# A change to a kernel

A Trainium2 kernel in raw Bass. Each change is traced through the code before it is run; then its result is given, and at the end why.

## The inputs

From the reference program:

~~~python
D_MODEL = 1024
BATCH = 1
SEQ = 512
DEPTH = 2
CONV_DIM = 512
CONV_WIDTH = 3
RET_HEADS = 4
RET_HEAD_DIM = 128
RET_DIM = RET_HEADS * RET_HEAD_DIM
GLA_HEADS = 4
GLA_KEY_HEAD_DIM = 64
GLA_VAL_HEAD_DIM = 128
GLA_KEY_DIM = GLA_HEADS * GLA_KEY_HEAD_DIM
GLA_VAL_DIM = GLA_HEADS * GLA_VAL_HEAD_DIM
GLA_GATE_RANK = 16
GLA_GATE_TAU = 16.0
N_BRANCHES = 3
CHUNK = 64
D_FF = (((8 * D_MODEL + 2) // 3 + 255) // 256) * 256
ROPE_BASE = 10000.0
EPS = 1e-6
IN_COLS = 3 * CONV_DIM + 4 * RET_DIM + 2 * GLA_KEY_DIM + 2 * GLA_VAL_DIM + GLA_GATE_RANK + N_BRANCHES * D_MODEL
DEPTH_2 = 1
HEAD_DIM = 64
D_MIX = D_MODEL
N_HEADS_A = (D_MIX // 2) // HEAD_DIM
N_KV_A = 2
N_HEADS_B = (D_MIX // 2) // HEAD_DIM
DILATED_CONFIGS = ((128, 1), (512, 4), (2048, 16))
Q_BLOCK = 128
GRID_W = 64
ROPE_THETA = 10000.0
D_FF_2 = 2816
NEG_INF = -1e30
A_Q = N_HEADS_A * HEAD_DIM
A_KV = N_KV_A * HEAD_DIM
B_QKV = N_HEADS_B * HEAD_DIM
QKV_COLS = A_Q + 2 * A_KV + 3 * B_QKV
def setup_inputs(seed=0):
    out = dict(first_inputs(seed))
    for name, value in second_inputs(seed + 1).items():
        if name != "x":
            out[name + "_2"] = value
    return out
def setup_inputs(seed=0):
    import zlib
    import numpy as np
    out = dict(_drawn_inputs(seed))
    spreads = {}
    factors = {'ffn1_pre_g_2': 7.795,
     'ffn1_post_g_2': 8.0,
     'mix_pre_g_2': 4.294,
     'mix_post_g_2': 21.3,
     'q_norm_g_2': 8.0,
     'k_norm_g_2': 8.0,
     'ffn2_pre_g_2': 36.863,
     'ffn2_post_g_2': 51.389}
    for name, (base, spread) in spreads.items():
        noise = np.random.default_rng([zlib.crc32(name.encode()), seed]).standard_normal(out[name].shape)
        drawn = base * np.exp(spread * noise) if base else spread * noise
        out[name] = __import__('jax').numpy.asarray(drawn.astype(out[name].dtype))
    for name, factor in factors.items():
        out[name] = (out[name] * factor).astype(out[name].dtype)
    return out
~~~

## The kernel

This version passes the check below. Parts that the changes do not touch are left out, as marked.

~~~python
import math
from contextlib import ExitStack
import numpy as np
import concourse.bass as bass
from concourse import mybir
F32 = mybir.dt.float32
F32R = mybir.dt.float32r
I32 = mybir.dt.int32
U32 = mybir.dt.uint32
ACT = mybir.ActivationFunctionType
ALU = mybir.AluOpType
AX = mybir.AxisListType
CONSTS = 16 * 4
EXP_LN = "natural_log_exp_and_others"
P = 128
T = 512
TT = T // P
D = 1024
KD = D // P
LAYERS = 2
EPS = 1e-6
CONV, RET, GKEY, GVAL, RANK = 512, 512, 256, 512, 16
HEADS = 4
DFF = 2816
FT = DFF // P
HD = 64
NEG = -1e30
LEVELS = (1, 128, 64, 32, 16, 8, 4, 2, 256, 512)
MASKED = LEVELS[1:8]
HALF = P // 2
Q_IN = 6
Q_S = 4
TH = T // 2
# ... lines 34 to 39 stand in the diff
LAST = len(LEVELS) - 1
CONV_LEVELS = {0: 1, 1: 2, 2: 3, 3: 4, 5: 5, 6: 6, 8: 7, 9: 8, 10: LAST}
BLK = 1024
RING = 4
RAW = 2
AHEAD = RING - 1
N_HEAD = 40
GATE_ST = 6
GATE_BLOCKS = 9
N_GATES = GATE_ST * GATE_BLOCKS
GATE_OUTS = 4 * GATE_ST
N_UP = 4
UP_TURNS = FT // 2
N_DOWN = 12
DOWN_TURNS = 2
DOWN_K = (8, 8, 6)
LEAD = 2
LEAD_F = 2 * LEAD
N_LEAD = N_UP * LEAD
PRODUCTS = 7
PIECES = 4
ST = (FT - LEAD_F) // 2
N_ST = PRODUCTS * ST
ST_FED = 2 * ST
N_FFN = N_LEAD + N_ST + N_DOWN * DOWN_TURNS
FFN_UNFED = N_ST - ST_FED
GATE_UNFED = N_GATES - 2 * GATE_ST
W_HALF = BLK // 2
KH = KD // 2
CONVERT = tuple(range(4, 14)) + (2, 3, 0, 1) + tuple(range(14, FT))
FIRST_DOWN = (4, 5, 6, 7, 2, 3, 0, 1)
N_LAYER = N_HEAD + N_GATES + KD + N_FFN
N_QKV = 18
E_SCORE = 14
COLS_GATE = 6 * BLK
COLS_DOWN = 4 * FT * P
COLS_FFN = FT * 2 * BLK + DOWN_TURNS * COLS_DOWN
COLS_LAYER = N_HEAD * BLK + GATE_ST * COLS_GATE + KD * BLK + COLS_FFN
COLS = LAYERS * COLS_LAYER + 2 * COLS_FFN + (N_QKV + KD) * BLK
OUT_FFN = N_UP * UP_TURNS + 4 * DOWN_TURNS
OUT_LAYER = N_HEAD + GATE_OUTS + KD + OUT_FFN
G_NEXT, G_MIX_POST, G_FFN_PRE, G_FFN_POST = 0, 8, 16, 24
P_CONV, P_RETGN, P_GLAGN, P_BA, P_WGA = 32, 44, 48, 52, 54
N_PAR = P_WGA + KD * RANK
H_FIRST, H_F1POST, H_MPRE, H_MPOST, H_F2PRE, H_F2POST, H_QN, H_KN = 0, 8, 16, 24, 32, 40, 48, 49
N_PAR2 = 50
C_ONES, C_IDENT, C_BD64 = range(3)
N_SQ = 3
def level_keys(n):
    return [f"gla{n}{i}" for i in range(HEADS if n in (0, LAST) else 2)]
class Blocks:
    def __init__(self, quads, s=0, unfed=0):
        self.quads, self.s, self.unfed = quads, s, unfed
    def n(self, p):
        return self.quads * 4 + (self.s + p)
    def slot(self, p):
        return (self.s + p) % RING
    def raw(self, p):
        return (self.s + p - self.unfed) % RAW
    def raw_uses(self, p):
        return self.quads * 2 + (self.s + p - self.unfed) // RAW
    def on(self, p, unfed=0):
        return Blocks(self.quads, self.s + p, self.unfed + unfed)
    def turn(self, j, blocks):
        return Blocks(self.quads + j * (blocks // 4), self.s, self.unfed)
def layer_blocks(li):
    return Blocks(0, li * N_LAYER, li * (GATE_UNFED + FFN_UNFED))
class Outs:
    def __init__(self, quads, s=0):
        self.quads, self.s = quads, s
    def bank(self, e):
        return (self.s + e) % 4
# ... lines 112 to 116 left out
    def __init__(self, sem, per, credit=0):
        self.sem, self.per, self.credit = sem, per, credit
    def upto(self, inst, n):
        return inst * self.per + (self.credit + n)
# ... lines 121 to 123 left out
def side_banks():
    layer = [("pre0", 7), ("tm0", 6), ("ga", 4), ("z0", 7), ("z1", 6)]
    layer += [(key, 4 + i % 4) for i, key in enumerate(k for n in range(len(LEVELS)) for k in level_keys(n))]
# ... lines 127 to 149 left out
def build(nc, dram):
    ctx = ExitStack()
    with ctx:
        top = [(nc.sbuf_base + 127) // 128 * 128]
        def place(name, shape, dt=F32, offset=None):
            size = 4 * math.prod(shape[1:])
            if offset is None:
# ... lines 157 to 201 left out
        ffn_out = place("ffn_out", [P, KD, T], F32, u_hi_at)
# ... lines 203 to 210 left out
        hn_r = region("hn_r", [P, 2, T], 44)
        g_cum = region("g_cum", [P, 2, T], 48)
        g_q = region("g_q", [P, 2, T], 52)
        g_k = region("g_k", [P, 2, T], 56)
        lev_e = region("lev_e", [P, 2, T], 60)
        lev_q = [region("lev_q0", [P, 2, T], 64), region("lev_q1", [P, 2, T], 44)]
        lev_k = [region("lev_k0", [P, 2, T], 68), region("lev_k1", [P, 2, T], 81)]
        r_r = region("r_r", [P, T], 86)
        c_t = region("c_t", [P, T], 72)
        c_z = region("c_z", [P, T + 2], 74)
        c_a = region("c_a", [P, T], 77)
        c_b = region("c_b", [P, T], 79)
        z_b = region("z_b", [P, 2, T], 81)
        rot_in = region("rot_in", [P, 2, T], 48)
        rot_s = region("rot_s", [P, 2, T], 52)
        y_b = region("y_b", [P, HEADS, T], 48)
        y_c = region("y_c", [P, HEADS, T], 56)
        r_q = region("r_q", [P, HEADS, T], 64)
        r_k = region("r_k", [P, HEADS, T], 72)
        r_v = region("r_v", [P, TT, RET], 80)
        ret_mask = region("ret_mask", [P, HEADS, T], 36)
        s_ret = region("s_ret", [P, 2, 1280], 16)
        yc_hi = region("yc_hi", [P, 4, T], 16, F32R)
        yc_lo = region("yc_lo", [P, 4, T], 24, F32R)
        yb_hi = region("yb_hi", [P, 4, T], 32, F32R)
        yb_lo = region("yb_lo", [P, 4, T], 40, F32R)
        mg_f = region("mg_f", [P, KD, T], 48)
        mg_lo = region("mg_lo", [P, KD, T], 48, F32R)
        mg_hi = region("mg_hi", [P, KD, T], 64, F32R)
        gm = region("gm", [P, 3, 2, KD // 2, T // 2], 64, F32R)
        hid_hi = region("hid_hi", [P, FT, T], 0, F32R)
        hid_lo = region("hid_lo", [P, FT, T], 44, F32R)
        hid_f = region("hid_f", [P, FT, T], 44)
        rx = region("rx", [P, 3, BLK], 0)
        cm = region("cm", [P, 4, 2, KH, TH], 12, F32R)
        u_f = region("u_f", [P, KD, T], 52)
        cm_f = region("cm_f", [P, 4, KH, TH], 68)
        sum_s = place("sum_s", [P, BLK], F32, sq_hi_at)
        sum_p = rx[:, 1, :]
        a_q = region("a_q", [P, 4, T], 0)
        a_k = region("a_k", [P, 1, T], 8)
        a_v = region("a_v", [P, TT, P], 10)
        a_lo = region("a_lo", [P, 5, T], 0, F32R)
        a_hi = [region("a_q_hi", [P, 4, T], 36, F32R)[:, j, :] for j in range(4)] + [place("a_k_hi", [P, T], F32R, scratch_at)[:, :]]
        d_lo = region("d_lo", [P, 8, T], 12, F32R)
        d_hi = region("d_hi", [P, 8, T], 52, F32R)
        warm_r = region("warm_r", [P, T], 24, F32R)
        d_q = region("d_q", [P, 4, T], 12)
        d_k = region("d_k", [P, 4, T], 20)
        d_v = region("d_v", [P, TT, T], 28)
        bias = region("bias", [P, TT, T], 44)
        rope_tab = region("rope_tab", [P, 4, T], 44)
        prob = region("prob", [P, 4, T], 68)
        prob_t = region("prob_t", [P, 4, T], 76)
        q_in = region("q_in", [P, Q_IN, T], 68)
        q_s = region("q_s", [P, Q_S, T], 80)
        q_r = S[4]
        v_f = S[1]
        ang = [region(f"ang{i}", [P, T], 26 + 2 * i) for i in range(4)]
        pos_i = region("pos_i", [P, T], 34, I32)
        ones_c = sq_consts[:, C_ONES, :]
        ident_c = sq_consts[:, C_IDENT, :]
        tgate, sq_h = S[0:2], S[2:4]
        z_a = S[0:2]
        gated_s = place("gated_s", [P, 2, 2, T], F32, scratch_at)
        f_s, f_a = S[0:2], S[2:4]
        sq_m = S[0:2]
        ps = [ctx.enter_context(nc.psum_tensor(f"bank{b}", [P, T], F32)) for b in range(8)]
        def sem(name):
            return ctx.enter_context(nc.semaphore(name))
        consts_in = sem("consts_in")
        gains_in = sem("gains_in")
# ... lines 283 to 288 stand in the diff
        warm_set = sem("warm_set")
        raw_in = [sem(f"raw_in{i}") for i in range(RAW)]
        hi_split = sem("hi_split")
        lo_split = sem("lo_split")
        block_done = sem("block_done")
        drained = [sem(f"drained{b}") for b in range(8)]
        filled = [sem(f"filled{b}") for b in range(8)]
        def ev(name, per, credit=0):
            return Event(sem(name), per, credit)
        x_ready = ev("x_ready", 2 * KD)
        u_hi_ev = ev("u_hi_done", 2 * KD)
        u_lo_ev = ev("u_lo_done", 2 * KD)
        sq_done = ev("sq_done", KD)
        acc_done = ev("acc_done", 13)
        r_done = ev("r_done", 3)
        out_sq = ev("out_sq", KD + 1)
        t_done = ev("t_done", 2 * (KD - 1))
        half_done = ev("half_done", 1)
        late_out = ev("late_out", 1)
        first_out = ev("first_out", 1)
        values_out = ev("values_out", 2 * (TT - 1))
        par_done = ev("par_done", 1)
        wa_split = ev("wa_split", 2)
        ga_hi = ev("ga_hi", 2)
        ga_lo = ev("ga_lo", 1)
        zeroed = ev("zeroed", 6)
        ga_split = ev("ga_split", 2)
        z_abs = ev("z_abs", 2)
        z_exp = ev("z_exp", 2)
        z_ln = ev("z_ln", 2)
        z_log = ev("z_log", 2)
        cum_done = ev("cum_done", 2)
        lev_d = ev("lev_d", LAST)
        lev_x = ev("lev_x", LAST)
        lev_qk = ev("lev_qk", LAST)
        r_squared = ev("r_squared", 1)
        conv_t = ev("conv_t", 4)
        conv_a = ev("conv_a", 12)
        conv_y = ev("conv_y", 4)
        y_hi = ev("y_hi", 12)
        y_lo = ev("y_lo", 12)
        rot_c = ev("rot_c", 8)
        rot_y = ev("rot_y", 8)
        rot_z = ev("rot_z", 8)
        rot_moved = [sem(f"rot_moved{i}") for i in range(2)]
        rv_sum = ev("rv_sum", 4)
        rv_cent = ev("rv_cent", 4)
        hn_sq = ev("hn_sq", 8)
        hn_hi = ev("hn_hi", 8)
        hn_lo = ev("hn_lo", 8)
        hn_rr = ev("hn_rr", 8)
        hn_y = ev("hn_y", 8)
        silu_g = ev("silu_g", 8)
        y_gated = ev("y_gated", 8)
        spilled = sem("spilled")
        x_back = sem("x_back")
        mix_x = ev("mix_x", KD)
        mix_sum = ev("mix_sum", 4)
        mix_hi = ev("mix_hi", 4)
        mix_lo = ev("mix_lo", 4)
        gate_extra_in = [sem(f"gate_extra_in{i}") for i in range(2)]
        branch_in = sem("branch_in")
        gate_sum = ev("gate_sum", 4 * GATE_ST)
        gate_fork = ev("gate_fork", 4 * GATE_ST)
        gate_right = ev("gate_right", GATE_ST)
        gate_sig = ev("gate_sig", 2 * GATE_ST)
        branch_half = ev("branch_half", 2 * GATE_ST)
        branch_free = [ev(f"branch_free{i}", GATE_ST) for i in range(4)]
        merged = ev("merged", 2 * KD)
        mg_hi_ev = ev("mg_hi_done", KD)
        mg_lo_ev = ev("mg_lo_done", KD)
        silu_f = ev("silu_f", LEAD_F)
# ... lines 361 to 387 left out
        def side(key, li=None):
            b, n = side_table[key]
            return Use(ps[b], drained[b], filled[b], n if li is None else li * side_per[b] + n)
# ... lines 391 to 405 left out
        def pe_block(pe, bl, p, ou, e, in_hi, in_lo, k0=0, kn=KD, first=True, last=True, each_k=None, order=None):
# ... lines 407 to 410 left out
            order = range(kn) if order is None else order
            for k in order:
                if each_k is not None:
# ... lines 414 to 418 left out
        def pe_values(pe, bl, p, ou, e, meanwhile=None):
            for q in range(4):
                s = bl.slot(p + q)
                pe.wait_ge(lo_split, bl.n(p + q) + (RAW + 1))
                for t in range(TT):
                    if q == 0:
                        pe.wait_ge(drained[ou.bank(e + t)], ou.uses(e + t) + 1)
                    if q == 3 and t == TT - 1 and meanwhile is not None:
# ... lines 427 to 462 left out
        def pe_sums_half(pe, key, s, hf, paired, li=None):
# ... lines 464 to 477 left out
        def pe_first(pe, bl, ou, s, sums_b):
# ... lines 479 to 485 left out
            def add(i, hf, ks):
                cols, b = token_half(hf), bl.slot(i)
                if hf == 0 and K_ORDER[0] in ks:
# ... lines 489 to 491 left out
                for k in ks:
                    pe.wait_ge(u_lo_ev.sem, u_lo_ev.upto(s, hf * KD + K_ORDER.index(k) + 1))
                    w = slice(k * P, (k + 1) * P)
                    mm = three(to[:, cols], w_hi[:, b, w], w_lo[:, b, w], u_hi[:, k, cols], u_lo[:, k, cols],
                               k == K_ORDER[0], k == K_ORDER[-1])
                    if beside and i == 0 and hf == 0 and k == K_ORDER[0]:
                        mm.then_inc(drained[ou.bank(0)], 1)
                    if hf == 1 and k == K_ORDER[-1]:
                        mm.then_inc(block_done, 1)
            for k in K_ORDER[:4]:
                for i in range(2):
                    add(i, 0, (k,))
            add(2, 0, K_ORDER[:4])
            sums_b()
            for k in K_ORDER[4:]:
                for i in range(3):
                    add(i, 0, (k,))
            for k in K_ORDER:
                for i in range(3):
                    add(i, 1, (k,))
        def pe_down_end(pe, bl, p, ou, e, key, s, li=None):
            for hf in range(2):
# ... lines 514 to 518 left out
                for q, kn in enumerate(DOWN_K):
# ... lines 520 to 551 left out
        def pe_turn_r(pe, key, s, li=None):
            use = side(key, li)
            pe.wait_ge(use.drained, use.n + 1)
            pe.wait_ge(r_done.sem, r_done.upto(s, 1))
# ... lines 556 to 566 left out
        def act_pre(act, s, gains, hf, a=0, b=KD):
            cols = token_half(hf)
            for i in range(a, b):
                k = K_ORDER[i]
                act.wait_ge(x_ready.sem, x_ready.upto(s, hf * KD + i + 1))
# ... lines 572 to 574 left out
        def act_first(act, gains, tiles):
            for k in tiles:
                act.wait_ge(x_ready.sem, x_ready.upto(0, k + 1))
# ... lines 578 to 580 left out
        def act_rsqrt(act, key, li=None, f=None):
# ... lines 582 to 584 left out
            if f is None:
# ... lines 586 to 590 left out
            nc.scalar.activation(r[:, :], r[:, :], ACT.Exp, scale=-0.5).then_inc(r_done.sem, 1)
        def act_rsqrt_half(act, key, hf, li=None, half=False, eps=EPS):
# ... lines 593 to 598 left out
            nc.scalar.activation(r[:, cols], r[:, cols], ACT.Exp, scale=-0.5).then_inc(r_done.sem, 1)
        def act_join_ffn(act, s, f, bl, ou, key, li, half, gains):
            p = 3 * KD
            if gains is not None:
# ... lines 603 to 607 left out
            if gains is not None:
                act_split(act, bl, p + 1)
                act_pre(act, s + 1, gains, 0, 0, 2)
                act_split(act, bl, p + 2)
                act_pre(act, s + 1, gains, 0, 2, 4)
            act.wait_ge(block_done, bl.n(p - 1) + (RING + 1))
            nc.scalar.activation(sq_m[1][:, TH:T], ps[LATE_BANK][:, 0:TH], ACT.Square).then_inc(out_sq.sem, 1)
            if gains is not None:
                act_pre(act, s + 1, gains, 0, 4, KD)
            act_rsqrt_half(act, key, 1, li, half, 0.0)
            if gains is not None:
                act_split(act, bl, p + 3)
                act_pre(act, s + 1, gains, 1)
        def act_join_mix(act, s, bl, p, ou, e, key, li, gains):
            act_split(act, bl, p + KD + 1)
            act.wait_ge(half_done.sem, half_done.upto(s, 1))
            act.wait_ge(acc_done.sem, acc_done.upto(s, 11))
            nc.scalar.activation(sq_m[0][:, :], ps[ou.bank(e + KD - 2)][:, :], ACT.Square).then_inc(out_sq.sem, 2)
            act_rsqrt_half(act, key, 0, li)
            act_pre(act, s + 1, gains, 0, 0, 1)
            act_split(act, bl, p + KD + 2)
            act_pre(act, s + 1, gains, 0, 1, 4)
            act.wait_ge(block_done, bl.n(p + KD - 1) + (RING + 1))
            act.wait_ge(acc_done.sem, acc_done.upto(s, 13))
            nc.scalar.activation(sq_m[1][:, :], ps[ou.bank(e + KD - 1)][:, :], ACT.Square).then_inc(out_sq.sem, 1)
            act_pre(act, s + 1, gains, 0, 4, KD)
            act_rsqrt_half(act, key, 1, li)
            act_split(act, bl, p + KD + 3)
            act_pre(act, s + 1, gains, 1)
        def act_r_tm(act, key, li=None):
            use = side(key, li)
            act.wait_ge(use.filled, use.n + 1)
            nc.scalar.activation(r_tm[:, :], use.mem[:, 0:T:P], ACT.Copy).then_inc(use.drained, 1)
            src = side(key, li)
            act.wait_ge(src.drained, src.n + 2)
        def dve_low(dve, s, gains, hf, i):
            cols, k = token_half(hf), K_ORDER[i]
            dve.wait_ge(u_hi_ev.sem, u_hi_ev.upto(s, hf * KD + i + 1))
            nc.vector.scalar_tensor_tensor(u_lo[:, k, cols], x[:, k, cols], gains[:, k:k + 1],
                                           u_hi[:, k, cols].bitcast(F32), ALU.mult, ALU.subtract).then_inc(u_lo_ev.sem, 1)
        def dve_first(dve, gains, k):
            dve.wait_ge(u_hi_ev.sem, u_hi_ev.upto(0, k + 1))
            nc.vector.scalar_tensor_tensor(u_lo[:, k, :], x[:, k, :], gains[:, k:k + 1],
                                           u_hi[:, k, :].bitcast(F32), ALU.mult, ALU.subtract).then_inc(u_lo_ev.sem, first_inc(k))
        def dve_squares(dve, s, order=K_ORDER):
            for k in range(1, KD):
                dve.wait_ge(sq_done.sem, sq_done.upto(s, k + 1))
                if k > 1:
                    dve.wait_ge(acc_done.sem, acc_done.upto(s, k - 1))
                nc.vector.tensor_tensor(acc[:, :], sq_x[:, order[0], :] if k == 1 else acc[:, :], sq_x[:, order[k], :],
                                        ALU.add).then_inc(acc_done.sem, 1)
        def act_out(act, s, m, bl, p, ou, e):
            act.wait_ge(block_done, bl.n(p) + (RING + 1))
            if m >= 2:
                act.wait_ge(acc_done.sem, acc_done.upto(s, 7 + max(m - 2, 1)))
            nc.scalar.activation(sq_m[m % 2][:, :], ps[ou.bank(e)][:, :], ACT.Square).then_inc(out_sq.sem, 1)
        def dve_out(dve, s, m, ou, e, gains, out, f=None):
            if m == 1 and f is not None:
                dve.wait_ge(out_sq.sem, out_sq.upto(s, 1))
                nc.vector.tensor_tensor(acc[:, :], acc[:, :], sq_m[0][:, :], ALU.add).then_inc(first_sq.sem, 1)
            if m >= 2:
                dve.wait_ge(out_sq.sem, out_sq.upto(s, m))
                if m > 2:
                    dve.wait_ge(acc_done.sem, acc_done.upto(s, 7 + m - 2))
                elif f is not None:
                    dve.wait_ge(first_sq.sem, first_sq.upto(f, 1))
                nc.vector.tensor_tensor(acc[:, :], sq_m[0][:, :] if m == 2 and f is None else acc[:, :], sq_m[(m - 1) % 2][:, :],
                                        ALU.add).then_inc(acc_done.sem, 1)
            use = result(ou, e)
            dve.wait_ge(out_sq.sem, out_sq.upto(s, m + 1))
            nc.vector.tensor_scalar(out[:, m, :], use.mem[:, :], gains[:, m:m + 1], None, ALU.mult).then_inc(use.drained, 1)
        def dve_last_square(dve, s, n):
            dve.wait_ge(out_sq.sem, out_sq.upto(s, n))
            dve.wait_ge(acc_done.sem, acc_done.upto(s, 7 + n - 2))
# ... lines 682 to 689 stand in the diff
                        ins = nc.vector.scalar_tensor_tensor(out[:, k, cols], bank, gains[:, k:k + 1], r[:, cols], ALU.mult, ALU.mult)
                    else:
                        free = None
                        ins = nc.vector.tensor_tensor(out[:, k, cols], out[:, k, cols], r[:, cols], ALU.mult)
                    if free is None:
                        seen += 1
# ... lines 696 to 702 stand in the diff
                if i >= LAG and next_gains is not None:
                    dve_low(dve, s + 1, next_gains, hf, i - LAG)
                    if i in splits:
                        dve_split(dve, *splits[i])
        def dve_join_ffn(dve, s, f, bl, ou, gains, out, next_gains):
            p, more = 3 * KD, next_gains is not None
            if more:
                dve_split(dve, bl, p)
            dve_last_square(dve, s, KD - 1)
            use = result(ou, KD - 2)
            dve.wait_ge(use.drained, use.n + 2)
            use = result(ou, KD - 1)
            dve.wait_ge(r_done.sem, r_done.upto(s, 2))
            dve_half(dve, s, 0, out, gains, next_gains, {KD - 1: (use.mem[:, 0:TH], use.drained, use.n + 2)},
                     {3: (bl, p + 1), 5: (bl, p + 2)})
            dve.wait_ge(r_done.sem, r_done.upto(s, 3))
            dve_half(dve, s, 1, out, gains, next_gains, {KD - 1: (ps[LATE_BANK][:, 0:TH], late_out.sem, late_out.upto(f, 1))}, {})
            if more:
                dve_split(dve, bl, p + 3)
                dve_squares(dve, s + 1)
        def dve_join_mix(dve, s, bl, p, ou, e, gains, out, next_gains):
            dve_split(dve, bl, p + KD + 1)
            if s % 2 == 0 and s < 4:
                dve.wait_ge(x_back, 16 * (s // 2 + 1))
            dve_last_square(dve, s, KD - 2)
            use = result(ou, e + KD - 3)
            dve.wait_ge(use.drained, use.n + 2)
            for hf in range(2):
                use = result(ou, e + KD - 2 + hf)
                late = {KD - 2: (use.mem[:, 0:TH], None, 0), KD - 1: (use.mem[:, TH:T], use.drained, use.n + 2)}
                dve.wait_ge(r_done.sem, r_done.upto(s, 2 + hf))
                dve_half(dve, s, hf, out, gains, next_gains, late, {5: (bl, p + KD + 2)} if hf == 0 else {})
            dve_split(dve, bl, p + KD + 3)
            dve_squares(dve, s + 1)
        def turn(bl, ou, j, blocks, outs):
            return bl.turn(j, blocks), Outs(ou.quads + j * (outs // 4), ou.s)
        A11, A21, A22, A12 = range(PIECES)
        OUT_A, OUT_B, OUT_C, OUT_D = range(4)
        DEST = (OUT_A, OUT_D, OUT_B, OUT_A, OUT_B, OUT_D, OUT_C)
        BY_GATE, BY_UP = range(2)
        LEFT, RIGHT = slice(0, TH), slice(TH, T)
        N1, MINUS_Z, T3, T4 = range(4)
        def st_piece(bl, f, j, i):
            if i == A21:
                return raw[:, bl.raw(N_LEAD + 1), :], raw_in[bl.raw(N_LEAD + 1)], 16 * (bl.raw_uses(N_LEAD + 1) + j) + 16
            b = (j + {A11: 0, A12: 1, A22: 2}[i]) % 3
            if b == 0:
                return raw[:, bl.raw(N_LEAD), :], raw_in[bl.raw(N_LEAD)], 16 * (bl.raw_uses(N_LEAD) + j) + 16
            return rx[:, 0 if b == 1 else 2, :], extra_in[b - 1], 16 * (f * ST + j) + 16
        def st_weights(bl, f, j, i):
            if i in (1, 5):
                return sum_p
            if i == 2:
                return sum_s[:, :]
            return st_piece(bl, f, j, {0: A11, 3: A12, 4: A21, 6: A22}[i])[0]
        def st_moving(i, k):
            if i == 0:
                return u_hi[:, k, LEFT], u_lo[:, k, LEFT]
            if i == 3:
                return u_hi[:, KH + k, LEFT], u_lo[:, KH + k, LEFT]
            if i == 5:
                return u_hi[:, KH + k, RIGHT], u_lo[:, KH + k, RIGHT]
            c = {1: N1, 2: MINUS_Z, 4: T3, 6: T4}[i]
            return cm[:, c, 0, k, :], cm[:, c, 1, k, :]
        def st_bank(o, which, of):
            return ps[o.bank(of)] if which == BY_GATE else ps[FIRST_BANK + of]
        def st_outs(ou, j):
            return ou.on(N_LEAD + 4 * j)
        def negated(k):
            return k >= LEAD_F and k % 2 == 1
        def pe_strassen(pe, s, f, bl, ou, pre, li):
            src = first_result(s)
# ... lines 775 to 802 left out
        def pe_ffn(pe, s, f, bl, ou, pre, post, li=None, more=True):
# ... lines 804 to 811 left out
            for m in range(KD - 1):
                k0 = 0
                for q, kn in enumerate(DOWN_K):
# ... lines 815 to 824 left out
        def act_ffn(act, s, f, bl, ou, pre, post, gains, li=None, half=False, next_gains=None):
# ... lines 826 to 886 left out
            def silu_21(j):
                use = result(st_outs(ou, j), OUT_C)
                act.wait_ge(use.drained, use.n + 2)
                nc.scalar.activation(S[4][:, RIGHT], S[4][:, RIGHT], ACT.Silu).then_inc(st_silu.sem, 1)
# ... lines 891 to 980 left out
            act_join_ffn(act, s, f, b1, o1, post, li, half, next_gains)
        def dve_ffn(dve, s, f, bl, ou, pre, li, post_gains, next_gains=None):
# ... lines 983 to 994 left out
            def combine(c):
                b11, b12 = u_f[:, 0:KH, LEFT], u_f[:, 0:KH, RIGHT]
                b21, b22 = u_f[:, KH:KD, LEFT], u_f[:, KH:KD, RIGHT]
# ... lines 998 to 1061 left out
            def gate_21(j):
# ... lines 1063 to 1065 left out
                emptied(nc.vector.scalar_tensor_tensor(S[4][:, RIGHT], bank(j, BY_GATE, OUT_C), -1.0, r[:, LEFT], ALU.mult, ALU.mult), j, BY_GATE, OUT_C)
            def up_21(j):
                after(j, 6, BY_UP)
                dve.wait_ge(st_silu.sem, st_silu.upto(f, 3 * j + 3))
                emptied(nc.vector.tensor_tensor(hid_f[:, tiles(j) + 1, LEFT], bank(j, BY_UP, OUT_C), S[4][:, RIGHT], ALU.mult), j, BY_UP, OUT_C)
            def add_p5(j, which):
# ... lines 1072 to 1074 left out
                emptied(nc.vector.tensor_tensor(S[2 + which][:, RIGHT], bank(j, which, OUT_B), S[0][:, token_half(which)], ALU.add), j, which, OUT_B)
# ... lines 1076 to 1078 left out
            def scale_right(j):
# ... lines 1080 to 1082 left out
                nc.vector.scalar_tensor_tensor(S[2][:, RIGHT], S[2][:, RIGHT], -1.0, r[:, RIGHT], ALU.mult, ALU.mult)
                use = result(o, OUT_D)
                dve.wait_ge(use.drained, use.n + 2)
                nc.vector.tensor_tensor(S[2][:, LEFT], S[2][:, LEFT], r[:, RIGHT], ALU.mult).then_inc(right_gate.sem, 1)
            def hidden_right(j):
# ... lines 1088 to 1090 left out
                nc.vector.tensor_tensor(hid_f[:, k:k + 2, RIGHT], S[3][:, :].rearrange("p (t n) -> p t n", t=2),
# ... lines 1092 to 1104 left out
            dve.wait_ge(r_done.sem, r_done.upto(s, 1))
# ... lines 1106 to 1176 left out
            for m in range(KD - 1):
                for q in range(3):
                    dve_split(dve, b1, 3 * m + q + AHEAD)
                dve_out(dve, s, m, o1, m, post_gains, ffn_out, f)
            dve_join_ffn(dve, s, f, b1, o1, post_gains, ffn_out, next_gains)
# ... lines 1182 to 1238 left out
        def gate_mixed(c, part):
            if c == G_N1:
                return (u_hi, u_lo)[part][:, 0:KH, RIGHT]
            return gm[:, c - 1, part, :, :]
        def gate_moving(i, k):
            if i in (0, 3, 5):
                tile, cols = {0: (k, LEFT), 3: (KH + k, LEFT), 5: (KH + k, RIGHT)}[i]
# ... lines 1246 to 1261 left out
        def _(sp):
# ... lines 1263 to 1270 left out
            def ffn(s, f, pre, li, bl, col):
# ... lines 1272 to 1278 left out
                for j in range(ST):
                    p = N_LEAD + PRODUCTS * j
                    if j == 0:
                        sp.wait_ge(r_done.sem, r_done.upto(s, 1))
# ... lines 1283 to 1298 left out
                for m in range(KD):
                    for q, kn in enumerate(DOWN_K):
# ... lines 1301 to 1317 left out
            x_load(3)
            for li in range(LAYERS):
                bl, col = layer_blocks(li), li * COLS_LAYER
                for i in range(N_HEAD):
                    if li > 0 or i >= 2:
                        load(bl, i, col + i * BLK, BLK)
                    if li > 0 and i == RING:
                        sp.wait_ge(x_ready.sem, x_ready.upto(2 * li, 2 * KD))
                        sp.dma_start(dram["out"], x[:, :, :]).then_inc(spilled, 16)
                    if i == RV + 3:
                        src = side("out3", li)
                        sp.wait_ge(src.drained, src.n + 2)
                        sp.dma_start(ret_mask[:, :, :], dram["ret_mask"]).then_inc(masks_in, 16)
                b, at = bl.on(N_HEAD), col + N_HEAD * BLK
                def piece(t, i):
                    to, arrived, _ = gate_piece(b, li, t, i)
                    c = at + t * COLS_GATE + (A22, A11, A21, A12).index(i) * BLK
                    sp.dma_start(to, dram["weights"][:, c:c + BLK]).then_inc(arrived, 16)
                def branch(t, s):
                    to, arrived, _ = branch_piece(li, t, s)
                    c = at + t * COLS_GATE + (4 + s) * BLK
                    sp.dma_start(to, dram["weights"][:, c:c + BLK]).then_inc(arrived, 16)
                sp.wait_ge(lo_split, b.n(0) + 1)
                piece(0, A11)
                sp.wait_ge(lo_split, b.n(1) + 1)
                piece(0, A21)
                sp.wait_ge(mix_lo.sem, mix_lo.upto(li, 3))
                piece(0, A22)
                sp.wait_ge(mix_lo.sem, mix_lo.upto(li, 4))
                piece(0, A12)
                b2 = b.on(N_GATES, GATE_UNFED)
                c2 = at + GATE_ST * COLS_GATE
                for t in range(GATE_ST):
                    p = t * GATE_BLOCKS
                    if t > 0:
                        sp.wait_ge(lo_split, b.n(p - 1) + (RAW + 1))
                    branch(t, 0)
                    if t + 1 < GATE_ST:
                        sp.wait_ge(gate_sum.sem, gate_sum.upto(li, 4 * t + 3))
                        piece(t + 1, A22)
                        sp.wait_ge(gate_sum.sem, gate_sum.upto(li, 4 * t + 4))
                        piece(t + 1, A11)
                        sp.wait_ge(lo_split, b.n(p + 4) + (RAW + 1))
                        piece(t + 1, A21)
                        sp.wait_ge(lo_split, b.n(p + 6) + (RAW + 1))
                        piece(t + 1, A12)
                    else:
                        sp.wait_ge(gate_sum.sem, gate_sum.upto(li, 4 * GATE_ST))
                        sp.dma_start(raw[:, b2.raw(0), :], dram["weights"][:, c2:c2 + BLK]).then_inc(raw_in[b2.raw(0)], 16)
                        sp.wait_ge(lo_split, b.n(p + 4) + (RAW + 1))
                        sp.dma_start(raw[:, b2.raw(1), :], dram["weights"][:, c2 + BLK:c2 + 2 * BLK]).then_inc(raw_in[b2.raw(1)], 16)
                    sp.wait_ge(lo_split, b.n(p + O_FIRST) + (RAW + 1))
                    branch(t, 1)
                b = b2
                c = N_HEAD * BLK + GATE_ST * COLS_GATE
                for i in range(2, KD):
                    load(b, i, col + (c + i * BLK), BLK)
                    if i == 3:
                        sp.wait_ge(lo_split, b.n(-1) + (RAW + 1))
                        sp.dma_start(x[:, :, :], dram["x" if li == 0 else "out"]).then_inc(x_back, 16)
                ffn(2 * li + 1, li, "pre1", li, b.on(KD), col + (c + KD * BLK))
            bl, col = layer_blocks(LAYERS), LAYERS * COLS_LAYER
            ffn(4, 2, "pre2", None, bl, col)
            bl, col = bl.on(N_FFN, FFN_UNFED), col + COLS_FFN
            for i in range(N_QKV + KD):
                load(bl, i, col + i * BLK, BLK)
                if i == RING:
                    sp.wait_ge(r_done.sem, r_done.upto(4, 3))
                    sp.dma_start(rope_tab[:, :, :], dram["rope_tab"]).then_inc(tables_in, 16)
                if i == N_QKV + AHEAD + RAW - 1:
                    sp.wait_ge(rope_y.sem, 13)
                    sp.dma_start(bias[:, :, :], dram["bias"]).then_inc(bias_in, 16)
# ... lines 1390 to 1396 stand in the diff
        def _(pool):
            credits = [(lo_split, RAW), (block_done, RING)] + [(d, 1) for d in drained]
            for i, (free, n) in enumerate(credits):
                nc.gpsimd.memset(wait_cell[:, i:i + 1], 0.0).then_inc(free, n)
            nc.gpsimd.memset(warm_r[:, :].bitcast(F32), 0.0).then_inc(warm_set, 1)
            for i in range(X_PARTS):
                pool.wait_ge(x_in[i], 16)
                c = len(credits) + i
                last = KD if i == X_PARTS - 1 else 0
                nc.gpsimd.memset(wait_cell[:, c:c + 1], 0.0).then_inc(x_ready.sem, KD // X_PARTS + last)
            for li in range(LAYERS):
                nc.gpsimd.memset(ga_w[:, :, :].bitcast(F32), 0.0).then_inc(zeroed.sem, 1)
                nc.gpsimd.memset(lev_q[0][:, :, :], 0.0).then_inc(zeroed.sem, 1)
                nc.gpsimd.memset(lev_k[0][:, :, :], 0.0).then_inc(zeroed.sem, 1)
                nc.gpsimd.memset(c_z[:, 0:2], 0.0).then_inc(zeroed.sem, 1)
                ou = layer_outs(li)
                for i in range(8):
                    to = (r_q if i < 4 else r_k)[:, i % 4, :]
                    if i == 0:
                        for h in (2, 3):
                            old = side(f"gla{LAST}{h}", li)
                            pool.wait_ge(old.filled, old.n + 1)
                    pool.wait_ge(drained[ou.bank(RQ + i)], ou.uses(RQ + i) + 2)
                    nc.gpsimd.tensor_tensor(to, rot_in[:, i % 2, :], ret_cos[:, :], ALU.mult).then_inc(rot_c.sem, 1)
                    pool.wait_ge(rot_z.sem, rot_z.upto(li, i + 1))
# ... lines 1422 to 1427 stand in the diff
                if n == 0:
                    for e in range(4):
                        pe.wait_ge(drained[layer_outs(li).bank(GQ + e)], layer_outs(li).uses(GQ + e) + 2)
                else:
                    pe.wait_ge(lev_qk.sem, lev_qk.upto(li, n))
                q, k = lev_q[(n - 1) % 2], lev_k[(n - 1) % 2]
                use = [side(key, li) for key in level_keys(n)]
                if n == 0:
                    for t in range(2):
                        for h in range(2):
                            pe.wait_ge(use[2 * t + h].drained, use[2 * t + h].n + 1)
                        for kt in range(TT):
                            for h in range(2):
                                mm = nc.tensor.matmul(use[2 * t + h].mem[:, tok(kt)], g_k[head_rows(h), t, tok(kt)],
                                                      g_q[head_rows(h), t, tok(kt)], start=True, stop=True)
                                if kt == TT - 1:
                                    mm.then_inc(use[2 * t + h].filled, 1)
                    return
                if n == LAST:
                    for t in range(2):
                        for h in range(2):
                            pe.wait_ge(use[2 * t + h].drained, use[2 * t + h].n + 1)
                        for kt in range(2):
                            for h in range(2):
                                mm = nc.tensor.matmul(use[2 * t + h].mem[:, kt * TH:kt * TH + TH], k[head_rows(h), t, tok(kt)],
                                                      q[head_rows(h), t, 0:TH], start=True, stop=True)
                                if kt == 1:
                                    mm.then_inc(use[2 * t + h].filled, 1)
                    return
                tiles = [0, 2] if LEVELS[n] == 256 else range(TT)
                size = T // 2 // len(tiles)
                for i, bank in enumerate(use):
                    pe.wait_ge(bank.drained, bank.n + 1)
                    for c, kt in enumerate(tiles):
                        cols = slice(c * size, (c + 1) * size)
                        mm = nc.tensor.matmul(by_head(bank.mem)[:, :, cols], k[:, i, tok(kt)], by_head(q[:, i, :])[:, :, cols],
                                              start=True, stop=True)
                    mm.then_inc(bank.filled, 1)
            def gla_out(h, li):
                if h % 2 == 0:
                    for t in range(TT):
                        pe.wait_ge(drained[layer_outs(li).bank(GV + t)], layer_outs(li).uses(GV + t) + 2)
                    for hh in range(2):
                        src = side(f"gla{LAST}{h + hh}", li)
                        pe.wait_ge(src.drained, src.n + 2)
                use = side(f"out{h}", li)
                pe.wait_ge(use.drained, use.n + 1)
                def add(kt, qt, n, s, first=False, last=False):
                    return nc.tensor.matmul(use.mem[:, tok(qt, n)], g_v[:, kt, tok(h)], s, start=first, stop=last)
                for i in range(TT):
                    add(i, i, 1, s_diag[:, h, tok(i)], i == 0)
                add(0, 1, 1, s_off[:, h, 0:128])
                add(2, 3, 1, s_off[:, h, 128:256])
                add(0, 2, 2, s_off[:, h, 256:512])
                add(1, 2, 2, s_off[:, h, 512:768], last=True).then_inc(use.filled, 1)
            def ret_scores(h, li):
                pe.wait_ge(rot_y.sem, rot_y.upto(li, 4 + h + 1))
                use = side(f"s{h}0", li)
                pe.wait_ge(use.drained, use.n + 1)
                nc.tensor.matmul(use.mem[:, :], r_k[:, h, tok(0)], r_q[:, h, :], start=True, stop=True).then_inc(use.filled, 1)
                use = side(f"s{h}1", li)
                pe.wait_ge(use.drained, use.n + 1)
                nc.tensor.matmul(use.mem[:, 0:384], r_k[:, h, tok(1)], r_q[:, h, tok(1, 3)], start=True, stop=True)
                nc.tensor.matmul(use.mem[:, 384:512], r_k[:, h, tok(3)], r_q[:, h, tok(3)], start=True, stop=True).then_inc(use.filled, 1)
                use = side(f"s{h}2", li)
                pe.wait_ge(use.drained, use.n + 1)
                nc.tensor.matmul(use.mem[:, 0:256], r_k[:, h, tok(2)], r_q[:, h, tok(2, 2)], start=True, stop=True).then_inc(use.filled, 1)
            def ret_out(h, li):
                for i in range(3):
                    src = side(f"s{h}{i}", li)
                    pe.wait_ge(src.drained, src.n + 2)
                if h == 0:
                    pe.wait_ge(rv_cent.sem, rv_cent.upto(li, 4))
# ... lines 1501 to 1659 left out
            def score(p):
# ... lines 1661 to 1670 left out
                for n, (q, k) in enumerate(((q_hi, k_hi), (q_lo, k_hi), (q_hi, k_lo))):
# ... lines 1672 to 1728 left out
        def _(act):
# ... lines 1730 to 1755 left out
            def take_off(n, li):
                for i, key in enumerate(level_keys(n)):
# ... lines 1758 to 1794 left out
            def layer(li):
# ... lines 1796 to 1806 left out
                act.wait_ge(r_done.sem, r_done.upto(s, 1))
# ... lines 1808 to 1869 left out
                def mixed_high(c):
# ... lines 1871 to 1874 left out
                    of = {G_N1: x[:, 0:KH, LEFT], G_T3: x[:, 0:KH, RIGHT], G_T4: x[:, KH:KD, LEFT], G_Z: x[:, KH:KD, RIGHT]}[c]
# ... lines 1876 to 1973 left out
                act_ffn(act, s + 1, li, b.on(KD), o.on(KD), "pre1", "post1", par[:, G_FFN_PRE:G_FFN_PRE + KD], li, next_gains=par[:, G_NEXT:G_NEXT + KD])
# ... lines 1975 to 1996 left out
            act_ffn(act, 4, 2, bl, ou, "pre2", "post2", par[:, G_NEXT:G_NEXT + KD], half=True, next_gains=par2[:, H_MPRE:H_MPRE + KD])
# ... lines 1998 to 2082 left out
        def _(dve):
# ... lines 2084 to 2114 left out
            def select(n, li):
                lev = LEVELS[n]
                for i, key in enumerate(level_keys(n)):
# ... lines 2118 to 2198 left out
            def layer(li):
# ... lines 2200 to 2210 left out
                for i in range(4):
                    if i > 1:
                        split(i)
                    if i == 0:
                        split(1)
                        dve.wait_ge(r_done.sem, r_done.upto(s, 1))
# ... lines 2217 to 2279 left out
                x11, x12, x21, x22 = x[:, 0:KH, LEFT], x[:, 0:KH, RIGHT], x[:, KH:KD, LEFT], x[:, KH:KD, RIGHT]
# ... lines 2281 to 2310 left out
                def mixed_low(c):
                    n = MIX_ORDER.index(c)
                    dve.wait_ge(mix_hi.sem, mix_hi.upto(li, n + 1))
                    of = {G_N1: x[:, 0:KH, LEFT], G_T3: x[:, 0:KH, RIGHT], G_T4: x[:, KH:KD, LEFT], G_Z: x[:, KH:KD, RIGHT]}[c]
# ... lines 2315 to 2366 left out
                def gate_below_right(t):
                    use = gate_result(t, OUT_B)
                    dve.wait_ge(gate_fork.sem, gate_fork.upto(li, 4 * t + 4))
                    nc.vector.tensor_tensor(gated_s[:, 1, :, RIGHT], halves_of(use), by_set(S[4][:, :]), ALU.add).then_inc(use.drained, 1)
                    dve.wait_ge(use.drained, use.n + 2)
                    nc.vector.scalar_tensor_tensor(gated_s[:, 1, :, RIGHT], gated_s[:, 1, :, RIGHT], -1.0, root(RIGHT), ALU.mult, ALU.mult)
                def gate_right_half(t):
                    use = gate_result(t, OUT_D)
                    done(t, 5)
                    nc.vector.tensor_tensor(gated_s[:, 0, :, RIGHT], halves_of(use), by_set(acc[:, :]), ALU.add).then_inc(use.drained, 1)
                    dve.wait_ge(use.drained, use.n + 2)
                    nc.vector.tensor_tensor(gated_s[:, 0, :, RIGHT], gated_s[:, 0, :, RIGHT], root(RIGHT), ALU.mult).then_inc(gate_right.sem, 1)
# ... lines 2379 to 2504 left out
            for n, part in enumerate(two_pi):
# ... lines 2506 to 2542 left out
            for i in range(18):
                if i > 1:
                    dve_split(dve, bl, i + AHEAD)
                if i == 0:
                    dve_split(dve, bl, 1 + AHEAD)
                    dve.wait_ge(r_done.sem, r_done.upto(5, 1))
# ... lines 2549 to 2732 left out
~~~

## The check

Each version is built for the chip and then run in the instruction-level simulator with its race detector on. The run must end, and the outputs must be finite and agree with the reference within bounds. A version can fail by a data race, a semaphore race, a deadlock, NaN or inf, wrong values, a read of memory that it has not written, or a refusal by the build. The simulator fills memory that was never written with NaN and refuses most reads of bytes that still belong to an earlier tile.

## Change 1, to the kernel above

~~~diff
--- before.py
+++ after.py
@@ -34,6 +34,7 @@
 LAG = 2
 K_ORDER = (6, 7, 0, 1, 2, 3, 4, 5)
 LATE_BANK = 5
+LAST_BY_POOL = K_ORDER[KD - 2:]
 FIRST_BANK = 4
 FIRST_NO = {1: 0, 3: 1, 4: 2, 5: 3, 6: 4}
 X_PARTS = 4
@@ -283,6 +284,8 @@
         positions_in = sem("positions_in")
         x_in = [sem(f"x_in{i}") for i in range(X_PARTS)]
         stored = sem("stored")
+        pool_scaled = sem("pool_scaled")
+        pool_joined = sem("pool_joined")
         masks_in = sem("masks_in")
         tables_in = sem("tables_in")
         bias_in = sem("bias_in")
@@ -682,8 +685,9 @@
             nc.vector.tensor_tensor(acc[:, :], acc[:, :], sq_m[(n - 1) % 2][:, :], ALU.add).then_inc(acc_done.sem, KD - n)
         def dve_half(dve, s, hf, out, gains, next_gains, late, splits):
             cols, scaled, seen = token_half(hf), {}, 0
+            own = KD - len(LAST_BY_POOL) if hf == 1 and next_gains is None else KD
             for i in range(KD + LAG):
-                if i < KD:
+                if i < own:
                     k = K_ORDER[i]
                     if k in late:
                         bank, free, n = late[k]
@@ -696,7 +700,7 @@
                         free, n = t_done.sem, t_done.upto(s, hf * (KD - 1) + seen)
                     scaled[i] = (free, n)
                     ins.then_inc(free, 1)
-                if 1 <= i <= KD:
+                if 1 <= i <= own:
                     k = K_ORDER[i - 1]
                     dve.wait_ge(*scaled[i - 1])
                     nc.vector.tensor_tensor(x[:, k, cols], x[:, k, cols], out[:, k, cols], ALU.add).then_inc(x_ready.sem, 1)
@@ -1390,7 +1394,10 @@
             ffn(6, 3, "pre4", None, bl.on(N_QKV + KD), col + (N_QKV + KD) * BLK)
             for i in range(2 * KD):
                 k, cols = K_ORDER[i % KD], token_half(i // KD)
-                sp.wait_ge(x_ready.sem, x_ready.upto(7, i + 1))
+                if i < 2 * KD - len(LAST_BY_POOL):
+                    sp.wait_ge(x_ready.sem, x_ready.upto(7, i + 1))
+                else:
+                    sp.wait_ge(pool_joined, i + 1 - (2 * KD - len(LAST_BY_POOL)))
                 sp.dma_start(dram["out"][:, k, cols], x[:, k, cols]).then_inc(stored, 16)
             sp.wait_ge(stored, 16 * 2 * KD)
         @block.gpsimd
@@ -1422,6 +1429,12 @@
                     pool.wait_ge(rot_c.sem, rot_c.upto(li, i + 1))
                     nc.gpsimd.tensor_tensor(to, to, rot_s[:, i % 2, :], ALU.add).then_inc(rot_y.sem, 1)
                 pool.wait_ge(x_ready.sem, x_ready.upto(li * 2 + 2, 2 * KD))
+            pool.wait_ge(r_done.sem, r_done.upto(7, 3))
+            pool.wait_ge(x_ready.sem, x_ready.upto(7, KD))
+            for n, k in enumerate(LAST_BY_POOL):
+                nc.gpsimd.tensor_tensor(ffn_out[:, k, RIGHT], ffn_out[:, k, RIGHT], r[:, RIGHT], ALU.mult).then_inc(pool_scaled, 1)
+                pool.wait_ge(pool_scaled, n + 1)
+                nc.gpsimd.tensor_tensor(x[:, k, RIGHT], x[:, k, RIGHT], ffn_out[:, k, RIGHT], ALU.add).then_inc(pool_joined, 1)
         @block.tensor
         def _(pe):
             def level(n, li):
~~~

### Trace

1. The diff, hunk by hunk.
 - Constants: `LAST_BY_POOL = K_ORDER[KD - 2:]`, with `K_ORDER = (6, 7, 0, 1, 2, 3, 4, 5)`, gives (4, 5).
 - Semaphores: `pool_scaled` and `pool_joined` are created as plain counters.
 - `dve_half`: `own` is 6 when `hf == 1 and next_gains is None`, else 8. It bounds both the scaling and the joining of x, touching `out`, `x`, `t_done` and `x_ready`.
 - SP: the last two of 16 stores wait on `pool_joined` at 1 and 2 instead of `x_ready`.
 - Pool: after the layer loop come two waits, on `r_done.upto(7, 3)` and `x_ready.upto(7, KD)`. Then, for k = 4 and 5, there is a multiply into `ffn_out[:, k, RIGHT]`, a wait, and an add into `x[:, k, RIGHT]`.

2. `dve_half` with `own` = 6. Which calls take it? `dve_join_mix` calls `dve_split` and `dve_squares(dve, s + 1)` unconditionally, and it passes its `next_gains` on. `dve_join_ffn` allows None through `more`, and `dve_ffn` has the default `next_gains=None`. The last feed-forward has no successor whose input it prepares, so its second half is the intended case. The loop runs i = 0..9. At i = 0, k = 6 is scaled. At i = 1, k = 7 is taken from `late` and the join of k = 6 runs. At i = 5, k = 3 is scaled. At i = 6, `1 <= 6 <= 6` still joins K_ORDER[5] = 3. From i = 7 on nothing runs. `scaled[i - 1]` exists for each join, so no key is missing. The late tile, k = 7, is not one of the pool's tiles.

3. Does the missing scaling disturb `t_done`? It has 14 per instance. The last instance now gets 7 in half 0 and 5 in half 1 (`seen` skips the late tile). A later instance would be off by two, but none follows this one, and the in-half waits are on counts already issued. This closes.

4. `x_ready` has 16 per instance. Instance 0 comes from the pool's load memsets: 2 + 2 + 2 + (2 + 8) = 16. The join of stage s produces instance s + 1, since `act_pre(act, s + 1, ...)` waits `x_ready.upto(s, ...)` with its own argument s + 1. The final stores wait instance 7: `x_ready.upto(7, i + 1)`, that is 112 + i + 1. The stage whose join makes instance 7 is therefore s = 6, matching `ffn(6, 3, "pre4", ...)`. In that instance DVE now makes 8 + 6 = 14 increments. SP asks for at most 112 + 14 = 126 when i = 13, and the total reaches 126. The shortened count is consistent.

5. SP's last two trips: i = 14 waits `pool_joined` at 14 + 1 - 14 = 1 for k = 4; i = 15 waits at 2 for k = 5. The pool's order is 4 then 5, so the tiles match. Both stores depend wholly on the pool getting that far.

6. Pool's first wait: `pool.wait_ge(r_done.sem, r_done.upto(7, 3))`. With `r_done = ev("r_done", 3)` and `upto` = inst * per + credit + n, the value is 7 * 3 + 0 + 3 = 24. Which instance numbering does `r_done` use? In `dve_join_ffn(dve, s, ...)`, the second half waits `r_done.upto(s, 3)` with the stage's own s, while the x it writes is instance s + 1. SP uses `r_done.upto(4, 3)` after the stage `ffn(4, 2, "pre2", ...)`. DVE uses `r_done.upto(5, 1)` at the attention stage. So `r_done` is indexed by the consuming stage, not by s + 1.

7. How high can `r_done` get? Stages are 0 and 1 (layer 0), 2 and 3 (layer 1), 4 (`pre2`), 5 (attention mixing) and 6 (`pre4`): seven in all. Each has three increments: one for the pre-normalisation (`upto(s, 1)`) and one for each half at the join (`upto(s, 2)` and `upto(s, 3)`), from `act_rsqrt` and `act_rsqrt_half`, each of which ends in `.then_inc(r_done.sem, 1)`. The total is 7 * 3 = 21. The last stage's second half on DVE itself needs `upto(6, 3)` = 21, reached by the `act_rsqrt_half(act, key, 1, ...)` of `act_join_ffn`. With `gains` None, nothing after that call there makes another root.

8. Could hidden lines supply three more? Some act lines, 1998 to 2082 among them, are left out. An extra increment before stage 6 would shift every later `upto` count of the kernel, letting DVE's wait for 21 pass before the root it guards. An extra trio after the last join would belong to a stage 7, and SP issues no weights for one: after `ffn(6, 3, ...)` come only the stores. The counter therefore stops at 21 against a wait for 24.

9. Consequence: the pool stops at its first added wait. `pool_scaled` and `pool_joined` stay 0. SP stores i = 0..13, then waits for `pool_joined` >= 1 for ever. `sp.wait_ge(stored, 16 * 2 * KD)`, that is 256, never passes either. No schedule avoids this.

10. The remaining places. Operands: the pool's are SBUF fp32 (`ffn_out`, `r`, `x`) with no PSUM, so the Trainium skill's rule that GpSimd cannot touch PSUM holds. The multiply-to-add dependency is covered by `pool.wait_ge(pool_scaled, n + 1)`. `ffn_out[:, 4:6, RIGHT]` is written earlier by DVE's `dve_out` for m = 4 and 5, before the joins in DVE's order. DVE waits each tile's drained semaphore at `use.n + 2` only for KD - 2. The pool's own wait on `x_ready.upto(7, KD)` = 120 follows half 0, which is later than those writes and behind their neighbours on DVE. Whether an explicit wait covers every one of them need not be settled, since the accesses never run.

11. Could anything fail sooner? DVE's first 14 joins and SP's first 14 stores keep their old waits, and the two new semaphores are incremented by one engine only. Nothing earlier in the program changes. The forecast is a hang: the pool waits for an `r_done` count of 24 where 21 is the most that arrives, and SP waits on the pool.

Verdict before the run: it deadlocks (chance of passing: 3 in 100).

### Result

The version deadlocked.

~~~text
DeadlockException: Deadlock detected!
simulate(): machine quiescent with 5 timeline(s) still parked — deadlock:
  Core 0: PL is stuck at I-1258 (EventSemaphore, just before kernel.py:1435): r_done (Sem140) is 21 and must be >= 24. Everything found on this core that adds to it has run; ACT I-24982 (Activation, kernel.py:602) is the last in program order.
  Core 0: PE is stuck at I-30805 (EventSemaphore, just after kernel.py:477): barrier_Pool_Activation_PE_DVE_SP_release (Sem97) is 0 and must be >= 1. PL I-30812 (EventSemaphore) would add 4, but comes 8 instructions after I-1258, where PL is stuck.
  Core 0: SP is stuck at I-1138 (DMACopy, kernel.py:1401): pool_joined (Sem109) is 0 and must be >= 1. PL I-1261 (TensorTensor, kernel.py:1437) would add 1, but comes 2 instructions after I-1258, where PL is stuck; 1 more instruction would add to it.
  Core 0: DVE is stuck at I-30807 (EventSemaphore, just after kernel.py:706): barrier_Pool_Activation_PE_DVE_SP_release (Sem97) is 0 and must be >= 1. PL I-30812 (EventSemaphore) would add 4, but comes 8 instructions after I-1258, where PL is stuck.
  Core 0: ACT is stuck at I-30803 (EventSemaphore, just after kernel.py:602): barrier_Pool_Activation_PE_DVE_SP_release (Sem97) is 0 and must be >= 1. PL I-30812 (EventSemaphore) would add 4, but comes 8 instructions after I-1258, where PL is stuck.
~~~

## Trying a fix

Steps 6 to 9 found this fault. `PL` parks on `r_done`, 21 against 24, because the added wait names instance 7 while the last stage is 6; `SP` then lacks `pool_joined`, and the barrier holds the rest. The repair must name stage 6; `x_ready.upto(7, KD)` is already right.

~~~diff
--- before.py
+++ after.py
@@ -1430,5 +1430,5 @@
                     nc.gpsimd.tensor_tensor(to, to, rot_s[:, i % 2, :], ALU.add).then_inc(rot_y.sem, 1)
                 pool.wait_ge(x_ready.sem, x_ready.upto(li * 2 + 2, 2 * KD))
-            pool.wait_ge(r_done.sem, r_done.upto(7, 3))
+            pool.wait_ge(r_done.sem, r_done.upto(6, 3))
             pool.wait_ge(x_ready.sem, x_ready.upto(7, KD))
             for n, k in enumerate(LAST_BY_POOL):
~~~

The wait becomes 6 * 3 + 3 = 21, the count reached, and it still guards the right half of `r`. `PE`, `DVE` and `ACT` had already reached the closing barrier, so no hidden wait of theirs remains. The risk is a race in the pool's accesses, which now run for the first time: `x_ready` at 120 orders them behind DVE's `dve_out` writes only if DVE's queue order counts. That seems likely, so a pass is expected. Chance of passing: 90 in 100.

The patched version passed the check.

The run confirms the forecast: the version ends without deadlock, race or wrong values in the simulator; it was not run on a chip. The patch cures the fault, since the pool's wait now names the last root that it needs. It gives up nothing: the pool still scales and joins the two tiles, and `SP` still stores them on `pool_joined`. The printed lines show no other place to mend.

## Why change 1 failed

An `r_done` wait takes the number of the stage whose roots it needs, while x made by stage s counts as instance s + 1 of `x_ready`. The rule comes from the code's own arithmetic. Before the change DVE scaled these tiles itself, behind its own `r_done.upto(s, 3)` in `dve_join_ffn`. A chip would hang too, as the debugging page of the Trainium skill names an unsatisfiable semaphore wait as a cause; that is not run.

The trace in hindsight. The forecast was right. Steps 6 and 7 decided it, and both hold. Step 10's "only for KD - 2" is too narrow: in half 0 `dve_half` also waits, through `scaled`, for tile KD - 1's drained semaphore at `use.n + 2`; the verdict does not rest on it.

Step 8 argued about left-out ACT lines; the message settles that, since nothing further adds to `r_done`. Step 9's chain through SP matches the report, which adds the three engines at the closing barrier.

Step 10 left open whether an explicit wait orders DVE's writes of `ffn_out` tiles 4 and 5 before the pool's use. The patched version runs those same accesses and met no race in the simulator, so the check finds no such fault there; a chip is not run.

To carry over. When work moves to another engine with waits on several counters, work out each wait's target and the total its producers reach, since counters used side by side may number the same stage differently, as `x_ready` at 7 and `r_done` at 6 do here.
